# A change to a kernel

A Trainium2 kernel in Tile. Each change is traced through the code before it is run; then its result is given, and at the end why.

## The inputs

From the reference program:

~~~python
D_MODEL = 1024
BATCH = 1
SEQ = 512
DEPTH = 1
N_HEADS_A = 8
N_KV_HEADS_A = 2
HEAD_DIM_A = 64
IDX_HEADS = 8
IDX_DIM = 64
TOPK_MAX = 256
Q_BLOCK = 128
CONV_CH = 512
CONV_WIDTH = 31
N_MEM = 256
MEM_HEADS = 4
MEM_HEAD_DIM = 128
N_BRANCHES = 3
N_GROUPS = 4
EXPERTS_PER_GROUP = 8
N_EXPERTS = N_GROUPS * EXPERTS_PER_GROUP
TOP_K_INNER = 2
D_FF_EXPERT = 256
ROPE_THETA = 10000.0
EPS = 1e-6
SPLIT_SIZES = (
    N_HEADS_A * HEAD_DIM_A,
    N_KV_HEADS_A * HEAD_DIM_A,
    N_KV_HEADS_A * HEAD_DIM_A,
    IDX_HEADS * IDX_DIM,
    IDX_DIM,
    IDX_HEADS,
    2 * CONV_CH,
    MEM_HEADS * MEM_HEAD_DIM,
    N_BRANCHES * D_MODEL,
)
IN_COLS = sum(SPLIT_SIZES)
kernel_name = "hybrid_dsa_conformer_memory_hiermoe"
_drawn_inputs = setup_inputs
def setup_inputs(seed: int = 0) -> dict:
    key = jax.random.key(seed)
    ks = jax.random.split(key, 28)
    f32 = jnp.float32
    L = DEPTH
    def nrm(k, shape, fan_in):
        return jax.random.normal(k, shape, f32) * (fan_in ** -0.5)
    def gain(k, shape):
        return 1.0 + 0.05 * jax.random.normal(k, shape, f32)
    def small(k, shape, s):
        return s * jax.random.normal(k, shape, f32)
    return {
        "x": jax.random.normal(ks[0], (BATCH, SEQ, D_MODEL), f32),
        "mem": jax.random.normal(ks[1], (BATCH, N_MEM, D_MODEL), f32),
        "g_mix": gain(ks[2], (L, D_MODEL)),
        "w_in": nrm(ks[3], (L, D_MODEL, IN_COLS), D_MODEL),
        "b_gate": small(ks[4], (L, N_BRANCHES * D_MODEL), 0.02),
        "g_qa": gain(ks[5], (L, HEAD_DIM_A)),
        "g_ka": gain(ks[6], (L, HEAD_DIM_A)),
        "g_idx_k": gain(ks[7], (L, IDX_DIM)),
        "conv_w": nrm(ks[8], (L, CONV_WIDTH, 1, CONV_CH), CONV_WIDTH),
        "conv_b": small(ks[9], (L, CONV_CH), 0.02),
        "ln_g": gain(ks[10], (L, CONV_CH)),
        "ln_b": small(ks[11], (L, CONV_CH), 0.02),
        "g_mem": gain(ks[12], (L, D_MODEL)),
        "w_mem_kv": nrm(ks[13], (L, D_MODEL, 2 * MEM_HEADS * MEM_HEAD_DIM), D_MODEL),
        "g_qm": gain(ks[14], (L, MEM_HEAD_DIM)),
        "g_km": gain(ks[15], (L, MEM_HEAD_DIM)),
        "w_br_a": nrm(ks[16], (L, N_HEADS_A * HEAD_DIM_A, D_MODEL), N_HEADS_A * HEAD_DIM_A),
        "w_br_b": nrm(ks[17], (L, CONV_CH, D_MODEL), CONV_CH),
        "w_br_m": nrm(ks[18], (L, MEM_HEADS * MEM_HEAD_DIM, D_MODEL), MEM_HEADS * MEM_HEAD_DIM),
        "w_o": nrm(ks[19], (L, D_MODEL, D_MODEL), D_MODEL),
        "g_ffn": gain(ks[20], (L, D_MODEL)),
        "w_rg": nrm(ks[21], (L, D_MODEL, N_GROUPS), D_MODEL),
        "b_rg": small(ks[22], (L, N_GROUPS), 0.01),
        "w_re": nrm(ks[23], (L, D_MODEL, N_EXPERTS), D_MODEL),
        "b_re": small(ks[24], (L, N_EXPERTS), 0.01),
        "w_up": nrm(ks[25], (L, N_EXPERTS, D_MODEL, 2 * D_FF_EXPERT), D_MODEL),
        "w_down": nrm(ks[26], (L, N_EXPERTS, D_FF_EXPERT, D_MODEL), D_FF_EXPERT),
    }
def setup_inputs(seed=0):
    import zlib
    import numpy as np
    out = dict(_drawn_inputs(seed))
    spreads = {}
    factors = {'b_gate': 6.985,
     'g_qa': 3.334,
     'g_ka': 4.107,
     'ln_b': 11.698,
     'g_mem': 3.831,
     'g_qm': 5.763,
     'g_km': 5.743,
     'b_rg': 10.811,
     'b_re': 14.3,
     'conv_b': 6.149,
     'ln_g': 4.329,
     'g_ffn': 3.533}
    for name, (base, spread) in spreads.items():
        noise = np.random.default_rng([zlib.crc32(name.encode()), seed]).standard_normal(out[name].shape)
        drawn = base * np.exp(spread * noise) if base else spread * noise
        out[name] = __import__('jax').numpy.asarray(drawn.astype(out[name].dtype))
    for name, factor in factors.items():
        out[name] = (out[name] * factor).astype(out[name].dtype)
    return out
~~~

## The kernel

This version passes the check below. Parts that the changes do not touch are left out, as marked.

~~~python
from contextlib import ExitStack
import numpy as np
import concourse.bass as bass
import concourse.tile as tile
from concourse import mybir
F32 = mybir.dt.float32
F32R = mybir.dt.float32r
F16 = mybir.dt.float16
BF16 = mybir.dt.bfloat16
I32 = mybir.dt.int32
U32 = mybir.dt.uint32
AF = mybir.ActivationFunctionType
ALU = mybir.AluOpType
AX = mybir.AxisListType
PSUM = bass.MemoryType.PSUM
DRAM = bass.MemoryType.DRAM
P = 128
D = 1024
S = 512
NT = S // P
KD = D // P
NH = 8
HD = 64
CC = 512
CW = 31
NM = 256
MH = 4
NG = 4
EPG = 8
NE = 32
FF = 256
NW = NE // 2
CAP = 64
EPS = 1e-6
BIG = 1.0e30
GONE = -3.0e38
NPRE = 4
JX = 9
def pair(j):
    e = (j // EPG) * 2 * EPG + j % EPG
    return e, e + EPG
TURN = list(range(NPRE, NW)) + list(range(NPRE))
TURN.insert(TURN.index(JX) + 2, NW)
EARLY = [e for j in TURN[:NPRE] for e in pair(j)]
ENGS = (mybir.EngineType.Pool, mybir.EngineType.Activation, mybir.EngineType.PE,
        mybir.EngineType.DVE, mybir.EngineType.SP)
C_OFF = {}
# ... lines 48 to 52 left out
C_KEEP = C_OFF["ident"][0]
C_COLS = _n
S_OFF = {}
# ... lines 56 to 61 left out
S_COLS = _n
W_KEYS = ([(n, c) for c in range(4) for n in ("cg", "ca", "qm")] + [(n, k) for n in ("kv", "wo") for k in range(KD)]
          + [("pj", b, c) for b in range(3) for c in range(4)] + [("gt", b, c) for b in range(3) for c in range(8)]
          + [("rkv", i) for i in range(3)] + [(n, i) for n in ("rqi", "rqa") for i in range(4)])
RING = 3
RING_A = 9
RING_B = 6
SPLIT = 3
RINGS = (("w3", RING_B), ("w1", RING_A), ("ot", 4), ("mg", 4), ("w", RING), ("wh", SPLIT), ("wl", SPLIT), ("xc", 2),
         ("hw", 3), ("hx", 2), ("wg", 1), ("s5", 2))
CONV_LOW = 1500
TOPK_LOW = 900
def build(nc, tc, I, O, dbg=None):
    V, A, G, T, SY = nc.vector, nc.scalar, nc.gpsimd, nc.tensor, nc.sync
    es = ExitStack()
    with es:
        cpool = es.enter_context(tc.tile_pool(name="cpool", bufs=1))
        wpool = es.enter_context(tc.tile_pool(name="wpool", bufs=RING))
        spool = es.enter_context(tc.tile_pool(name="spool", bufs=SPLIT))
        mpool = es.enter_context(tc.tile_pool(name="mpool", bufs=1))
        dpool = es.enter_context(tc.tile_pool(name="dpool", bufs=1, space=DRAM))
        h2d = dpool.tile([S, D], F32, name="h2d")
        def mark(label):
            if dbg and hasattr(dbg, "mark"):
                dbg.mark(label)
        xt0 = [mpool.tile([P, D], F32, name=f"x{t}", tag="mg", bufs=4) for t in range(NT)]
        p1a, p1b, pps = ExitStack(), ExitStack(), ExitStack()
        hp = es.enter_context(tc.tile_pool(name="hp", bufs=1, side="right"))
        bp = p1b.enter_context(tc.tile_pool(name="bp", bufs=1, side="right"))
        gp = p1a.enter_context(tc.tile_pool(name="gp", bufs=1))
        cst = cpool.tile([P, C_KEEP], F32, name="cst")
        csg = gp.tile([P, C_COLS - C_KEEP], F32, name="csg")
        sm = gp.tile([P, S_COLS], F32, name="sm")
        A.dma_start(sm[:, 0:2 * KD], I["sm"][:, 0:2 * KD])
        C = {k: cst[:, a:b] if b <= C_KEEP else csg[:, a - C_KEEP:b - C_KEEP] for k, (a, b) in C_OFF.items()}
        Q = {k: sm[:, a:b] for k, (a, b) in S_OFF.items()}
        ident = C["ident"]
        identr = cpool.tile([P, P], F32R, name="identr")
        tri16 = cpool.tile([P, 2 * P], BF16, name="tri16")
        nhalf = cpool.tile([P, 16], F32, name="nhalf")
        G.memset(nhalf, -0.5)
        def small(name, n, dt=F32, tag="small", bufs=16):
            return cpool.tile([P, n], dt, name=name, tag=tag, bufs=bufs)
        def split_into(wh, wl, w):
            A.copy(wh, w)
            V.tensor_sub(wl, w, wh.bitcast(F32))
        def raw_w(*key):
            w = wpool.tile([P, 1024], F32, name="w", tag="w")
            SY.dma_start(w, I["wp"][W_KEYS.index(key)])
            return w
        def split_w(w, n=1024):
            wh = spool.tile([P, 1024], F32R, name="wh", tag="wh")
            wl = spool.tile([P, 1024], F32R, name="wl", tag="wl")
            split_into(wh[:, :n], wl[:, :n], w[:, :n])
            return wh, wl
        def next_w(*key, n=1024):
            return split_w(raw_w(*key), n)
        def rsqrt(out, src, mul, add):
            V.tensor_scalar(out, src, mul, add, op0=ALU.mult, op1=ALU.add)
            G.tensor_tensor(out, out, nhalf[:, :out.shape[1]], op=ALU.pow)
        def evac_split(hi, lo, ps, scale=None):
            if scale is None:
                A.copy(hi, ps)
                V.tensor_sub(lo, ps, hi.bitcast(F32))
            else:
                A.activation(hi, ps, AF.Copy, scale=scale)
                V.scalar_tensor_tensor(lo, ps, scale, hi.bitcast(F32), op0=ALU.mult, op1=ALU.subtract)
        def mm3(ps, ah, al, bh, bl, first, last):
            T.matmul(ps, ah, bh, start=first, stop=False)
            T.matmul(ps, ah, bl, start=False, stop=False)
            T.matmul(ps, al, bh, start=False, stop=last)
        pp = pps.enter_context(tc.tile_pool(name="pp", bufs=1, space=PSUM))
        def mmt(name="mm"):
            return pp.tile([P, 512], F32, name=name, tag="mm", bufs=3)
        def pvt(name="pv"):
            return pp.tile([P, 512], F32, name=name, tag="pv", bufs=1)
        def sct(name="sc"):
            return pp.tile([P, 512], F32, name=name, tag="sc", bufs=2)
        def trt(dt=F32):
            return pp.tile([P, 512], dt, name="tr", tag="tr", bufs=2)
        BUFS = dict(A=8, B=8, gt=8, y=4, pt=5, ph=2, pl=2, ms=4)
        def g2(tag, name, dt=F32, shape=(P, 512)):
            pool = bp if tag in ("A", "B") else gp
            return pool.tile(list(shape), dt, name=name, tag=tag, bufs=BUFS[tag])
        def h_pairs(name):
            hi, lo = [], []
            for k in range(KD):
                if k >= 3:
                    x2 = hp.tile([P, 1024], F32R, name=f"{name}{k}", tag="hw" if k < 6 else "hx", bufs=3 if k < 6 else 2)
                    hi.append(x2[:, 0:512])
                    lo.append(x2[:, 512:1024])
                    continue
                tags = ("xh", "xl") if k < 2 else ("th", "ah")
                hi.append(hp.tile([P, 512], F32R, name=f"{name}h{k}", tag=tags[0], bufs=2 if k < 2 else 1))
                lo.append(hp.tile([P, 512], F32R, name=f"{name}l{k}", tag=tags[1], bufs=2 if k < 2 else 1))
            return hi, lo
        def ot_pair(name):
            return [[hp.tile([P, 2, S], F32R, name=f"{name}{v}{i}", tag="ot", bufs=4) for i in range(2)] for v in "hl"]
        conv_w = gp.tile([P, 4 * CW], F32, name="conv_wh")
        bgate = gp.tile([P, 24], F32, name="bgate")
        lng = gp.tile([P, 8], F32, name="lng")
        gqk = gp.tile([P, 1], F32, name="gqk")
        b_r = cpool.tile([P, 36], F32, name="b_r")
        gwr = cpool.tile([P, KD * 36], F32, name="gwr")
        def rope_tables(g, name):
            t = gp.tile([P, NT, 4, 32], F32, name=name)
            cos = C["cos"].rearrange("p (t d) -> p t d", t=NT)
            sin = C["sin"].rearrange("p (t d) -> p t d", t=NT)
            g1 = g[:, None, 0:32].to_broadcast([P, NT, 32])
            g2_ = g[:, None, 32:64].to_broadcast([P, NT, 32])
            V.tensor_mul(t[:, :, 0, :], cos, g1)
            V.tensor_mul(t[:, :, 1, :], sin, g2_)
            V.tensor_mul(t[:, :, 2, :], cos, g2_)
            V.tensor_mul(t[:, :, 3, :], sin, g1)
            return t
        def sum_sq(ss, xt, on_act, tag="ms"):
            junk = g2(tag, "junk", BF16, (P, D))
            if on_act:
                A.activation(junk, xt, AF.Square, accum_out=ss)
            else:
                V.tensor_tensor_reduce(junk, xt, xt, scale=1.0, scalar=0.0, op0=ALU.mult, op1=ALU.add, accum_out=ss)
        mark("mem kv")
        kv_raw = [raw_w("kv", 0)]
        mx = [hp.tile([P, D], F32, name=f"m{i}", tag=("hx", "hw")[i // 2], bufs=2 + i // 2) for i in range(4)]
        SY.dma_start(mx[0], I["memt"][0])
        kv_raw.append(raw_w("kv", 1))
        SY.dma_start(mx[1], I["memt"][1])
        SY.dma_start(csg[:, 0:P], I["cst"][:, C_KEEP:C_KEEP + P])
        kv_raw.append(raw_w("kv", 2))
        mh = [g2("A", f"mh{k}", F32R) for k in range(4)]
        ml = [g2("A", f"ml{k}", F32R) for k in range(4)]
# ... lines 193 to 197 left out
        def transpose_x():
            for k in range(KD):
                ps = (trt if k % 2 == 0 else sct)()
                for t in range(NT):
                    T.transpose(ps[:, t * P:(t + 1) * P], xn[2 * t + k // 4][:, (k % 4) * P:(k % 4 + 1) * P], ident)
                evac_split(hh[k], hl[k], ps, Q["g_mix"][:, k:k + 1])
# ... lines 204 to 257 left out
        ident = identr.bitcast(F32)
        def cm_unit(ps, wh, wl, rh=None, rl=None, parts=1):
            rh, rl = rh or hh, rl or hl
            n = len(rh)
            for i in range(parts):
                for a, b in ((wh, rh), (wl, rh), (wh, rl)):
                    for k in range(i * n // parts, (i + 1) * n // parts):
                        T.matmul(ps, a[:, k * P:(k + 1) * P], b[k], start=(a is wh and b is rh and k == 0),
                                 stop=(b is rl and k == n - 1))
        mark("conv")
        U = [gp.tile([P, CW - 1 + S], F32, name=f"u{c}", tag="u", bufs=4) for c in range(4)]
        Y = [None] * 4
        def conv_tap(c, j):
            w = conv_w[:, c * CW + j:c * CW + j + 1]
            if j == 0:
                Y[c] = g2("y", f"y{c}")
                V.tensor_scalar(Y[c], U[c][:, 0:S], w, Q["conv_b"][:, c:c + 1], op0=ALU.mult, op1=ALU.add)
            else:
                V.scalar_tensor_tensor(Y[c], U[c][:, j:j + S], w, Y[c], op0=ALU.mult, op1=ALU.add)
# ... lines 277 to 303 left out
        QM, PM = {}, {}
# ... lines 305 to 344 left out
        def mem_s2(h):
            pts = PM.pop(h)
            pv = pvt("pvm")
            for b in range(2):
                ps = trt()
                for t in range(NT):
                    o = (t % 2) * 256 + b * P
                    T.transpose(ps[:, t * P:(t + 1) * P], pts[t // 2][:, o:o + P], ident)
                ph, pl = g2("ph", "pmh", F32R), g2("pl", "pml", F32R)
                evac_split(ph, pl, ps)
                mm3(pv, vmh[b][:, h * P:(h + 1) * P], vml[b][:, h * P:(h + 1) * P], ph, pl, b == 0, b == 1)
            evac_split(omh[h // 2][:, h % 2, :], oml[h // 2][:, h % 2, :], pv)
        def gate_unit(b, c):
            ps = mmt("gate")
            cm_unit(ps, *next_w("gt", b, c))
            t = g2("gt", "gt")
            A.activation(t, ps, AF.Tanh, scale=0.5, bias=bgate[:, b * 8 + c:b * 8 + c + 1])
            return t
        MG = [None] * 4
        def merged(c):
            if MG[c // 2] is None:
                MG[c // 2] = mpool.tile([P, 1024], F32, name=f"mg{c // 2}", tag="mg", bufs=4)
            return MG[c // 2][:, (c % 2) * 512:(c % 2 + 1) * 512]
        def proj_units(b, gates, oh, ol, post=None):
            for c2 in range(4):
                for i in range(2):
                    c = 2 * c2 + i
                    if len(gates) <= c:
                        gates.append(gate_unit(b, c))
                wh, wl = next_w("pj", b, c2)
                for i in range(2):
                    c = 2 * c2 + i
                    ps = mmt("proj")
                    cm_unit(ps, wh[:, i * 512:(i + 1) * 512], wl[:, i * 512:(i + 1) * 512],
                            [oh[k // 2][:, k % 2, :] for k in range(4)], [ol[k // 2][:, k % 2, :] for k in range(4)], 2)
                    g = gates[c]
                    if MG[c // 2] is None or b == 2:
                        V.scalar_tensor_tensor(merged(c), g, 1.0, ps, op0=ALU.add, op1=ALU.mult)
                    else:
                        V.scalar_tensor_tensor(g, g, 1.0, ps, op0=ALU.add, op1=ALU.mult)
                        V.tensor_add(merged(c), merged(c), g)
# ... lines 386 to 389 left out
        for h in range(MH + 1):
            if h < MH:
                mem_s1(h)
            if h + 1 < MH:
                qm_unit(h + 1)
            elif len(gm) < 4:
                gm.append(gate_unit(2, len(gm)))
            if h >= 1:
                mem_s2(h - 1)
            if len(gm) < 4 and h > 0:
                gm.append(gate_unit(2, len(gm)))
        mark("A proj")
        def tm_group(cols, per, tiles, raws):
            ps = [mmt(f"tm{t}") if i < 3 else pvt(f"tm{t}") for i, t in enumerate(tiles)]
            k = 0
            while k < KD:
                nk = min(per, KD - k)
                wh, wl = next_w(raws, k // per, n=nk * cols)
                for j in range(nk):
                    for i, t in enumerate(tiles):
                        mm3(ps[i][:, 0:cols], hh[k][:, t * P:(t + 1) * P], hl[k][:, t * P:(t + 1) * P],
                            wh[:, j * cols:(j + 1) * cols], wl[:, j * cols:(j + 1) * cols], k == 0, k == KD - 1)
                    k += 1
            out = []
            for i, t in enumerate(tiles):
                r = g2("pt", raws)
                A.copy(r[:, 0:cols], ps[i][:, 0:cols])
                out.append(r)
            return out
        tq = rope_tables(Q["g_qa"], "tq")
# ... lines 420 to 439 left out
        wix = gp.tile([P, 32], F32, name="wix")
# ... lines 441 to 493 left out
        QI = {}
# ... lines 495 to 500 left out
        def idx_scores(t):
            n = (t + 1) * P
            sc = gp.tile([P, CW - 1 + S], F32, name=f"score{t}", tag="u", bufs=4)[:, 0:n]
# ... lines 504 to 519 left out
        def topk(t):
            with tc.high_priority(offset=-TOPK_LOW):
                for r in range(16):
                    v8 = small(f"v8{t}", 8, tag="v8", bufs=4)
                    V.max(v8, sel[t])
                    V.match_replace(sel[t], v8, sel[t], GONE)
                V.tensor_scalar(sel[t], sel[t], GONE * 0.5, -BIG, op0=ALU.is_gt, op1=ALU.mult)
# ... lines 527 to 532 left out
        rsa = gp.tile([P, 32], F32, name="rsa")
        raws = tm_group(512, 2, range(NT), "rqa")
        QA = {}
# ... lines 536 to 577 left out
        PA = {}
# ... lines 579 to 626 left out
        for n in range(len(steps) + 1):
            if n < len(steps):
                a_s1(*steps[n])
            if 0 < n < len(steps):
                ga.append(gate_unit(0, len(ga)))
            if n >= 1:
                a_s2(*steps[n - 1])
        ga.append(gate_unit(0, len(ga)))
        mark("proj A")
        proj_units(0, ga, oah, oal)
# ... lines 637 to 645 left out
        ea = es.enter_context(tc.tile_pool(name="ea", bufs=1, reuse_waits="tile"))
        rp = es.enter_context(tc.tile_pool(name="rp", bufs=1, side="right", reuse_waits="tile"))
        at_pos = {}
        def expert_at(e):
            return nc.values_load(ordi[0:1, e:e + 1], engines=(mybir.EngineType.SP,), min_val=0, max_val=NE - 1,
                                  skip_runtime_bounds_check_because="an index of 32 values")
        def chunk(e, c):
            if e in EARLY:
                return I["we"][e, c]
            if e not in at_pos:
                at_pos[e] = expert_at(e)
            return I["we"][bass.ds(at_pos[e], 1), c].rearrange("o p n -> (o p) n")
        seq = []
        for j, last in zip(TURN + [None], [None] + TURN):
            if j is not None and j != NW:
                seq += [(e, c) for c in range(3) for e in pair(j)]
            if last is not None and last != NW:
                seq += [(e, 4 + f) for f in range(2) for e in pair(last)]
            if j is not None and j != NW:
                seq += [(e, 3) for e in pair(j)]
        pools = dict(ot=hp, hw=hp, hx=hp, w3=rp, xc=rp, w1=ea, w=wpool, wh=spool, wl=spool, s5=ea, wg=ea, mg=mpool)
        slots = [tag for tag, n in RINGS for _ in range(n)]
        bufs = {tag: slots.count(tag) for tag in slots}
        fetched, used = [], [0]
        def fetch(count, behind=None):
            for n in range(len(fetched), min(len(fetched) + count, len(seq))):
                tag = slots[n % len(slots)]
                w = pools[tag].tile([P, 1024], F32, name="we", tag=tag, bufs=bufs[tag])
                if behind is not None and tag == "s5":
                    G.tensor_copy(w[:, 0:1], behind[:, 0:1])
                e, c = seq[n]
                SY.dma_start(w, chunk(e, c))
                fetched.append(w)
        def expert_raw(e, c):
            n = used[0]
            assert seq[n] == (e, c)
            used[0] += 1
            if len(fetched) <= n:
                fetch(n + 1 - len(fetched))
            w, fetched[n] = fetched[n], None
            return w
        def eat(tag, name, bufs=1, dt=F32):
            return ea.tile([P, 1024], dt, name=name, tag=tag, bufs=bufs)
        x_v = I["xt"].rearrange("k p n -> p k n")
        X = []
        for c in range(KD // 2):
            xt = rp.tile([P, 2, S], F32, name=f"xr{c}", tag="xc", bufs=2)
            SY.dma_start(xt, x_v[:, 2 * c:2 * c + 2])
            X.append(xt)
        wo_raw = [raw_w("wo", c) for c in range(KD)]
        gB = eat("wg", "gB")
        A.dma_start(gB, I["gf"].to_broadcast([P, D]))
        out_v = O["out"][0:S, :].rearrange("(t p) d -> p t d", p=P)
        h2d_v = h2d.rearrange("(t p) d -> p t d", p=P)
        fetch(RING_B + RING_A + 4 + 4)
        lg = sct("lg")
        zz = eat("s4a", "zz")
        G.memset(zz[:, 0:148], 0.0)
        T.matmul(lg[:, 0:148], zz[:, 0:P], zz[:, 0:148], start=True, stop=False)
        lists = pvt("lists")
        def back(c, xs):
            ps = trt()
            for t in range(NT):
                T.transpose(ps[:, t * P:(t + 1) * P], xs[:, t * P:(t + 1) * P], ident)
            ys = eat("s5", "x1t", 2)
            if c < KD - 2:
                A.activation(xs[:, 512:1024], ps, AF.Square)
                V.reduce_sum(sqs[:, :, c], xs[:, 512:1024].rearrange("p (t d) -> p t d", t=NT), axis=AX.X)
            A.copy(ys[:, 0:512], ps)
            g = gB[:, None, c * P:(c + 1) * P].to_broadcast([P, NT, P])
            V.tensor_mul(ys[:, 512:1024].rearrange("p (t d) -> p t d", t=NT), ps.rearrange("p (t d) -> p t d", t=NT), g)
            y3 = ys.rearrange("p (s t d) -> p s t d", s=2, t=NT)
            (SY if c >= KD - 2 else A).dma_start(h2d_v[:, :, c * P:(c + 1) * P], y3[:, 1])
            A.dma_start(out_v[:, :, c * P:(c + 1) * P], y3[:, 0])
        sqs = ea.tile([P, NT, KD], F32, name="sqs")
        XS = [None] * KD
        def logits(c):
            xs = XS[c]
            for t in range(NT):
                T.matmul(lg[:, t * 36:(t + 1) * 36], xs[:, t * P:(t + 1) * P], gwr[:, c * 36:(c + 1) * 36],
                         start=False, stop=False)
                if c >= KD - 2:
                    T.matmul(lg[:, 144 + t:145 + t], xs[:, 512 + t * P:512 + (t + 1) * P], C["ones"][:, 0:1],
                             start=False, stop=(c == KD - 1 and t == NT - 1))
            return xs
        for c in range(KD):
            ps = mmt("wo")
            wh, wl = split_w(wo_raw[c])
            for k in range(KD):
                if c >= 1 and k == 4:
                    back(c - 1, logits(c - 1))
                mm3(ps, wh[:, k * P:(k + 1) * P], wl[:, k * P:(k + 1) * P], mgh[k], mgl[k], k == 0, k == KD - 1)
            xs = eat(("s4a", "s4b")[c % 2], "x1c", 1 + c % 2)
            V.tensor_add(xs[:, 0:512], ps, X[c // 2][:, c % 2])
            if c >= KD - 2:
                A.activation(xs[:, 512:1024], xs[:, 0:512], AF.Square)
            XS[c] = xs
        sq7 = small("sq7", NT)
        V.reduce_sum(sq7, sqs[:, :, 0:KD - 2], axis=AX.X)
        V.tensor_scalar(sq7, sq7, 1.0 / D, EPS, op0=ALU.mult, op1=ALU.add)
        xs = logits(KD - 1)
        back(KD - 1, xs)
        def busy_pe(n, x, w=ident):
            junk = mmt("junk")
            for _ in range(n):
                T.matmul(junk, w, x, start=True, stop=True)
        busy_pe(5, xs[:, 512:1024])
        fetch(RING + 2 * SPLIT + 2)
        mark("router")
        scr, taken = eat("wg", "scratch"), [0]
        def r3(name, *dims, at=None, dt=F32):
            n = int(np.prod(dims))
            if at is None:
                at = taken[0]
                taken[0] += n
            assert at + n <= 1024
            t_ = scr[:, at:at + n]
            if dt is not F32:
                t_ = t_.bitcast(dt)
            ax = " ".join(f"a{i}" for i in range(len(dims)))
            return t_, t_.rearrange(f"p ({ax}) -> p {ax}", **{f"a{i}": d_ for i, d_ in enumerate(dims)})
        rs = small("rsx", NT)
        V.scalar_tensor_tensor(rs, lg[:, 144:144 + NT], 1.0 / D, sq7, op0=ALU.mult, op1=ALU.add)
        G.tensor_tensor(rs, rs, nhalf[:, 0:NT], op=ALU.pow)
        _, L = r3("lgs", NT, 36)
# ... lines 771 to 776 left out
        _, pr = r3("pr", NT, NG)
        pm = small("pm", NT)
        V.scalar_tensor_tensor(pr, d4, 0.0, C["pri"][:, None, :].to_broadcast([P, NT, NG]), op0=ALU.is_equal, op1=ALU.mult)
        V.reduce_max(pm, pr, axis=AX.X)
# ... lines 781 to 790 left out
        _, oh = r3("oh", NT, 2, NE)
        V.tensor_tensor(oh, C["iota32"][:, None, None, :].to_broadcast([P, NT, 2, NE]),
                        i8[:, :, 0:2, None].to_broadcast([P, NT, 2, NE]), op=ALU.is_equal)
        i8f2 = cpool.tile([P, NT, 2], F32, name="picks")
        V.tensor_copy(i8f2, i8[:, :, 0:2])
        WS = ea.tile([P, NT * NE], BF16, name="wsum")
        V.tensor_add(WS.rearrange("p (t e) -> p t e", t=NT), oh[:, :, 0, :], oh[:, :, 1, :])
        R = sct("rank")
# ... lines 799 to 801 left out
        V16 = ea.tile([P, 2 * NT, NE], F16, name="slot_tok")
        V.tensor_mul(V16.rearrange("p (t k) e -> p t k e", t=NT), oh,
                     C["tok"][:, :, None, None].to_broadcast([P, NT, 2, NE]))
        SLOT = cpool.tile([P, 2 * NT], F32, name="slot")
        rk_at = taken[0]
        _, rk = r3("rk", NT, 2, NE)
# ... lines 808 to 810 left out
        def one_hot(rt, sl):
            V.tensor_tensor(rt[:, 0:2 * NT * CAP].rearrange("p (i s) -> p i s", s=CAP),
                            C["iota"][:, None, 0:CAP].to_broadcast([P, 2 * NT, CAP]),
                            sl[:, :, None].to_broadcast([P, 2 * NT, CAP]), op=ALU.is_equal)
        def list_mm(ps, rt, val):
            for i in range(2 * NT):
                for h in range(2):
                    T.matmul(ps[h * CAP:(h + 1) * CAP], rt[:, i * CAP:(i + 1) * CAP], val(i, h),
                             start=(i == 0), stop=(i == 2 * NT - 1))
        V16v = V16.rearrange("p n (q h i) -> p n h q i", q=2, h=2)
        def token_lists(ps, rt):
            list_mm(ps[:, 0:NW].rearrange("p (q i) -> p q i", q=2), rt, lambda i, h: V16v[:, i, h])
        def slot_tokens(ps, pool, tag, n=NW):
            idx = pool.tile([P, n], I32, name=tag + "idx")
            V.tensor_scalar_add(idx, ps[:, 0:n], float(S))
            return idx
        def slot_scales(ps, pool, tag, n=NW):
            hr = pool.tile([P, n], F32, name=tag + "hr")
            V.tensor_copy(hr, ps[:, 0:n])
            wt = pool.tile([P, n], F32, name=tag + "wt")
            V.tensor_mul(wt, ps[:, n:2 * n], hr)
            return hr, wt
        RB = eat("s4b", "soh16", 2).bitcast(F16)
        one_hot(RB, SLOT)
        token_lists(lists, RB)
        first = slot_tokens(lists, ea, "f")
# ... lines 837 to 846 left out
        V.reduce_sum(se, e4, axis=AX.X)
        w2 = cpool.tile([P, NT, 2], F32, name="w2")
# ... lines 849 to 854 left out
        eq = es.enter_context(tc.tile_pool(name="eq", bufs=1, space=PSUM, reuse_waits="tile"))
        def ht(tag, name, dt=F32):
            return hp.tile([P, 512], dt, name=name, tag=tag, bufs=2 if tag in ("xh", "xl") else 1)
# ... lines 858 to 860 left out
        def gather(j, ix, col=None):
            col = j if col is None else col
            G.indirect_dma_start(out=xg[j % len(xg)].bitcast(F32), out_offset=None, in_=h2d,
                                 in_offset=bass.IndirectOffsetOnAxis(ap=ix[:, col:col + 1], axis=0),
                                 bounds_check=S - 1, oob_is_err=False)
        XT = {}
        def order_experts():
            k8 = small("k8", 8)
            V.max(k8, key)
            most2, busyf = cpool.tile([P, 16], U32, name="most2"), small("busyf", 2)
            V.max_index(most2[:, 0:8], k8, key)
            V.tensor_copy(busyf[:, 0:1], most2[:, 0:1])
            g2x, gk = small("g2x", 2), small("gk", NE, tag="key", bufs=4)
            V.scalar_tensor_tensor(gk, C["iota32"], busyf[:, 0:1], C["grp"], op0=ALU.is_equal, op1=ALU.mult)
            V.reduce_max(g2x[:, 0:1], gk, axis=AX.X)
            other, k8b = small("other", NE, tag="key", bufs=4), small("k8b", 8)
            V.tensor_scalar(other, C["grp"], g2x[:, 0:1], -1024.0, op0=ALU.is_equal, op1=ALU.mult)
            V.tensor_add(other, other, key)
            V.max(k8b, other)
            V.max_index(most2[:, 8:16], k8b, other)
            V.tensor_copy(busyf[:, 1:2], most2[:, 8:9])
            V.scalar_tensor_tensor(gk, C["iota32"], busyf[:, 1:2], C["grp"], op0=ALU.is_equal, op1=ALU.mult)
            V.reduce_max(g2x[:, 1:2], gk, axis=AX.X)
            turn, dx = small("turn", 2), small("dx", 1)
            V.tensor_scalar(turn[:, 0:1], g2x[:, 0:1], 3.0, None, op0=ALU.is_equal)
            V.tensor_scalar(turn[:, 1:2], g2x[:, 1:2], 2.0, turn[:, 0:1], op0=ALU.is_equal, op1=ALU.max)
            V.tensor_sub(dx, busyf[:, 1:2], busyf[:, 0:1])
            V.tensor_mul(dx, dx, turn[:, 1:2])
            V.tensor_add(H2[:, 0:1], busyf[:, 0:1], dx)
            V.tensor_sub(H2[:, 1:2], busyf[:, 1:2], dx)
            ok, dd = cpool.tile([P, 2], F32, name="stays"), small("dd", 2)
            lk = small("lk", 2 * NE, tag="lk", bufs=1)
            V.tensor_copy(ORD, C["iota32"])
            for h in range(2):
                V.scalar_tensor_tensor(lk[:, h * NE:(h + 1) * NE], C["iota32"], H2[:, h:h + 1], C["late"], op0=ALU.is_equal, op1=ALU.mult)
            V.reduce_max(ok, lk.rearrange("p (h e) -> p h e", h=2), axis=AX.X)
            for h in range(2):
                V.scalar_tensor_tensor(dd[:, h:h + 1], H2[:, h:h + 1], -float(pair(JX)[h]), ok[:, h:h + 1], op0=ALU.add, op1=ALU.mult)
            for h in range(2):
                V.tensor_scalar_mul(lk[:, h * NE:(h + 1) * NE], lk[:, h * NE:(h + 1) * NE], dd[:, h:h + 1])
                V.tensor_sub(ORD, ORD, lk[:, h * NE:(h + 1) * NE])
                x = pair(JX)[h]
                V.tensor_add(ORD[:, x:x + 1], ORD[:, x:x + 1], dd[:, h:h + 1])
            V.tensor_copy(ordi, ORD)
            xr, far = small("xr", 12), small("far", 2)
            V.tensor_scalar(far, ok, C["far"], None, op0=ALU.mult)
            V.scalar_tensor_tensor(far, H2, 6.0 * P, far, op0=ALU.mult, op1=ALU.add)
            for h in range(2):
                V.tensor_scalar(xr[:, 6 * h:6 * h + 6], C["rows"], far[:, h:h + 1], None, op0=ALU.add)
            V.tensor_copy(xrow, xr)
        H2 = cpool.tile([P, 2], F32, name="h2x")
        ORD = cpool.tile([P, NE], F32, name="order")
        ordi = cpool.tile([P, NE], I32, name="ordi")
        xrow = cpool.tile([P, 12], I32, name="xrow")
        VT = ea.tile([P, 2 * NT, 2, NE], F32, name="slot_val")
        VTv = VT.rearrange("p n a (q h i) -> p n h a q i", q=2, h=2)
        def scale_lists(ps, rt):
            list_mm(ps[:, 0:2 * NW].rearrange("p (a q i) -> p a q i", a=2, q=2), rt, lambda i, h: VTv[:, i, h])
        def place():
            oht = hp.tile([P, 512], F32, name="oht", tag="ah", bufs=1)
# ... lines 921 to 926 left out
            lists = eq.tile([P, 512], F32, name="lists2", tag="dn", bufs=2)
# ... lines 928 to 932 left out
            RT = eat("s4b", "soh", 2)
            one_hot(RT, SLOT)
            scales = eq.tile([P, 512], F32, name="scales", tag="dn", bufs=2)
            scale_lists(scales, RT)
            return (midx,) + slot_scales(scales, cpool, "m")
        mxi = cpool.tile([P, NW + 1], I32, name="mxi")
        SLOT2 = cpool.tile([P, 2 * NT], F32, name="slot2")
        def further():
# ... lines 941 to 949 left out
            X16 = cpool.tile([P, 2 * NT, 2], F16, name="xtok")
            V.tensor_mul(X16.rearrange("p (t k) h -> p t k h", t=NT), mk,
                         C["tok"][:, :, None, None].to_broadcast([P, NT, 2, 2]))
            XV = cpool.tile([P, 2 * NT, 2, 2], F32, name="xval")
# ... lines 954 to 956 left out
            XB = eat("s4b", "soh16x", 2).bitcast(F16)
            one_hot(XB, beyond)
            extra = eq.tile([P, FF], F32, name="extra", tag="at", bufs=2)
            list_mm(extra[:, 0:1], XB, lambda i, h: X16[:, i, h:h + 1])
            xl = (slot_tokens(extra, cpool, "x", 1),)
            XR = eat("s4b", "sohx", 2)
            one_hot(XR, beyond)
            extra = eq.tile([P, FF], F32, name="extra2", tag="at", bufs=2)
            list_mm(extra[:, 0:2], XR, lambda i, h: XV[:, i, h, :])
            xl += slot_scales(extra, cpool, "x", 1)
            cn = eq.tile([P, FF], F32, name="count2", tag="at", bufs=2)
# ... lines 968 to 980 left out
        def window_x(j, hold=None):
            xt = [ht("xh", "xt"), ht("xl", "xt")]
            for i in range(2):
                ps = eq.tile([P, 512], F32R, name="xtr", tag="tr", bufs=2)
                for k in range(4):
                    o = (4 * i + k) * P
                    T.transpose(ps[:, k * P:(k + 1) * P], xg[j % len(xg)][:, o:o + P], identr)
                (A.copy if i or j == 0 else V.tensor_copy)(xt[i], ps.bitcast(F32))
            return xt
        acts = ht("th", "acts")
        def activate(ps, lst, j, col=None):
            col = j if col is None else col
            hr, wt = lst[1][:, col:col + 1], lst[2][:, col:col + 1]
            ac = acts[:, (j % 2) * FF:(j % 2 + 1) * FF]
            A.activation(ac, ps[:, 0:FF], AF.Silu, scale=hr)
            V.scalar_tensor_tensor(ac, ps[:, FF:2 * FF], wt, ac, op0=ALU.mult, op1=ALU.mult)
            return ac
        def scatter(j, yp, ix, col=None):
            col = j if col is None else col
            y = eat("s4b", "y", 2)
            A.copy(y[:, 0:512], yp[0])
            V.tensor_copy(y[:, 512:1024], yp[1])
            G.indirect_dma_start(out=O["out"], out_offset=bass.IndirectOffsetOnAxis(ap=ix[:, col:col + 1], axis=0),
                                 in_=y, in_offset=None, bounds_check=S - 1, oob_is_err=False, compute_op=ALU.add)
        def up(xt, c, ws, ps):
            for i in range(2):
                k = 2 * c + i
                o = (k % 4) * P
                for h in range(2):
                    T.matmul(ps[h * CAP:(h + 1) * CAP], xt[k // 4][:, o + h * CAP:o + (h + 1) * CAP],
                             ws[h][:, i * 512:(i + 1) * 512], start=(k == 0), stop=(k == KD - 1))
        def act_t(ac, j):
            pt = eq.tile([P, FF], F32, name="atr", tag="at", bufs=2)
            for f in range(2):
                T.transpose(pt[:, f * P:(f + 1) * P], ac[:, f * P:(f + 1) * P], ident)
            at = acth[:, (j % 2) * FF:(j % 2 + 1) * FF]
            V.tensor_copy(at, pt)
            return at
        def down(at, f, ws, yp):
            for n in range(2):
                for h in range(2):
                    T.matmul(yp[n][h * CAP:(h + 1) * CAP], at[:, f * P + h * CAP:f * P + (h + 1) * CAP],
                             ws[h][:, n * 512:(n + 1) * 512], start=(f == 0), stop=(f == 1))
        def lists_of(b):
            j = TURN[b]
            return (xlist, 0) if j == NW else (mlist, j)
        def fill(b):
            if b <= NW:
                lst, col = ((first,), TURN[b]) if b < NPRE else lists_of(b)
                gather(b, lst[0], col)
        we_rows = I["we"].rearrange("e c p n -> (e c p) n")
        def again(c):
            for h in range(2):
                G.indirect_dma_start(out=kept[c][h], out_offset=None, in_=we_rows,
                                     in_offset=bass.IndirectOffsetOnAxis(ap=xrow[:, 6 * h + c:6 * h + c + 1], axis=0),
                                     bounds_check=NE * 6 * P - 1, oob_is_err=False)
        kept = {}
        def weights(b, c):
            j = TURN[b]
            if j == NW:
                return kept[c]
            ws = [expert_raw(e, c) for e in pair(j)]
            if j == JX:
                kept[c] = ws
            return ws
        def down_all(b):
            yp = [eq.tile([P, 512], F32, name=f"dn{n}", tag="dn", bufs=2) for n in range(2)]
            for f in range(2):
                down(AT[b], f, weights(b, 4 + f), yp)
            if TURN[b] == JX:
                for f in range(2):
                    again(4 + f)
            lst, col = lists_of(b)
            scatter(b, yp, lst[0], col)
        AC, AT = {}, {}
        fill(0)
        fill(1)
        fetch(len(slots) - len(fetched), first)
        XT[0] = window_x(0)
        order_experts()
        fill(2)
        for b in range(NW + 1):
            ps = eq.tile([P, 512], F32, name="up", tag="up", bufs=2)
            for c in range(4):
# ... lines 1065 to 1069 left out
                if c == 2:
                    if b >= 1:
                        AT[b - 1] = act_t(AC.pop(b - 1), b - 1)
                    if b + 1 <= NW:
                        XT[b + 1] = window_x(b + 1)
# ... lines 1075 to 1077 left out
                up(XT[b], c, weights(b, c), ps)
            if TURN[b] == JX:
                for c in range(4):
                    again(c)
            lst, col = lists_of(b)
            AC[b] = activate(ps, lst, b, col)
        AT[NW] = act_t(AC.pop(NW), NW)
        down_all(NW)
        mark("overflow")
        def value(i):
            return nc.values_load(mxi[0:1, i:i + 1], min_val=0, max_val=S,
                                  skip_runtime_bounds_check_because="a count of at most 512 tokens")
        def extra_windows(j, sl):
            ids = [expert_at(e) for e in pair(j)]
            with tc.For_i(0, S // CAP - 1, 1):
                V.tensor_scalar_add(sl, sl, -float(CAP))
                ps = eq.tile([P, 512], F32, name="lists2", tag="tr", bufs=2)
                rb = eat("wg", "soh16o").bitcast(F16)
                one_hot(rb, sl)
                token_lists(ps, rb)
                idx = slot_tokens(ps, ea, "o")
                ro = eat("wg", "soh2")
                ps = eq.tile([P, 512], F32, name="scales2", tag="tr", bufs=2)
                one_hot(ro, sl)
                scale_lists(ps, ro)
                lst = (idx,) + slot_scales(ps, ea, "o")
                gather(j, lst[0])
                xt = window_x(j)
                ps = eq.tile([P, 512], F32, name="up", tag="up", bufs=2)
                def chunks(c):
                    ws = []
                    for e in ids:
                        w = rp.tile([P, 1024], F32, name="w3", tag="w3", bufs=RING_B)
                        SY.dma_start(w, I["we"][bass.ds(e, 1), c].rearrange("o p n -> (o p) n"))
                        ws.append(w)
                    return ws
                for c in range(4):
                    up(xt, c, chunks(c), ps)
                at = act_t(activate(ps, lst, j), j)
                yp = [eq.tile([P, 512], F32, name=f"dn{n}", tag="dn", bufs=2) for n in range(2)]
# ... lines 1118 to 1128 left out
def layout(x, mem, g_mix, w_in, b_gate, g_qa, g_ka, g_idx_k, conv_w, conv_b, ln_g, ln_b, g_mem, w_mem_kv,
           g_qm, g_km, w_br_a, w_br_b, w_br_m, w_o, g_ffn, w_rg, b_rg, w_re, b_re, w_up, w_down):
    f = lambda a: np.ascontiguousarray(np.asarray(a))
    w_in = f(w_in)[0]
    wk = w_in.reshape(KD, P, -1).transpose(1, 0, 2)
    def cm(cols):
        return wk[:, :, cols].reshape(P, 1024)
    ch = {}
    wkv = f(w_mem_kv)[0].reshape(KD, P, 1024)
    wo = f(w_o)[0].reshape(KD, P, 1024).transpose(1, 0, 2)
    for c in range(4):
        ch["cg", c] = cm(slice(1864 + c * P, 1864 + (c + 1) * P))
        ch["ca", c] = cm(slice(1352 + c * P, 1352 + (c + 1) * P))
        ch["qm", c] = cm(slice(2376 + c * P, 2376 + (c + 1) * P))
    for k in range(KD):
        ch["kv", k] = wkv[k]
        ch["wo", k] = wo[:, :, k * P:(k + 1) * P].reshape(P, 1024)
    for b, w in enumerate((w_br_a, w_br_b, w_br_m)):
        w = f(w)[0].reshape(4, P, 4, 2, P).transpose(2, 1, 3, 0, 4)
        for c in range(4):
            ch["pj", b, c] = w[c].reshape(P, 1024)
        for c in range(8):
            ch["gt", b, c] = cm(slice(2888 + b * 1024 + c * P, 2888 + b * 1024 + (c + 1) * P))
    def tm(name, idx, per):
        w = np.concatenate([wk[:, :, a:b] for a, b in idx], axis=2)
        for i, k in enumerate(range(0, KD, per)):
            c = w[:, k:k + per].reshape(P, -1)
            if c.shape[1] < 1024:
                c = np.concatenate([c, np.zeros((P, 1024 - c.shape[1]), np.float32)], axis=1)
            ch[name, i] = c
    tm("rkv", [(512, 640), (1280, 1344), (640, 768), (1344, 1352)], 3)
    tm("rqi", [(768, 1280)], 2)
    tm("rqa", [(0, 512)], 2)
    wp = np.stack([ch[k] for k in W_KEYS])
    up = f(w_up)[0].reshape(NE, 4, 2, P, 512).transpose(0, 1, 3, 2, 4).reshape(NE, 4, P, 1024)
    dn = f(w_down)[0].reshape(NE, 2, P, 1024)
    we = np.ascontiguousarray(np.concatenate([up, dn], axis=1))
    def col(a, n):
        return f(a)[0].reshape(n, P).T
    def row(a):
        a = f(a)[0]
        return np.broadcast_to(a, (P, a.shape[0]))
    cw = f(conv_w)[0][:, 0, :].reshape(CW, 4, P).transpose(2, 1, 0).reshape(P, 4 * CW)
    wr = np.concatenate([f(w_rg)[0], f(w_re)[0]], axis=1).reshape(KD, P, 36).transpose(1, 0, 2).reshape(P, -1)
    parts = dict(g_mix=col(g_mix, KD), g_mem=col(g_mem, KD), b_gate=col(b_gate, 24), conv_b=col(conv_b, 4),
                 ln_g=col(ln_g, 4), ln_b=col(ln_b, 4), g_qm=col(g_qm, 1), g_km=col(g_km, 1), conv_w=cw,
                 g_qa=row(g_qa), g_k=np.concatenate([row(g_ka), row(g_ka), row(g_idx_k)], axis=1),
                 g_ffn=col(g_ffn, KD), b_r=np.concatenate([row(b_rg), row(b_re)], axis=1), w_r=wr, pad=np.zeros((P, 1), np.float32))
    sm = np.ascontiguousarray(np.concatenate([parts[k] for k in S_OFF], axis=1).astype(np.float32))
    x, mem = f(x)[0], f(mem)[0]
    return dict(x=x.reshape(NT, P, D), xt=np.ascontiguousarray(x.T).reshape(KD, P, S), mem=mem.reshape(2, P, D),
                memt=np.ascontiguousarray(mem.T.reshape(2, 4, P, 256).transpose(0, 2, 1, 3)).reshape(2, P, D), wp=wp, we=we, sm=sm,
                gf=f(g_ffn), cst=constants())
def constants():
    p = np.arange(P)
    inv = (10000.0 ** (-np.arange(32) / 32.0)).astype(np.float32)
    ang = (np.arange(S, dtype=np.float32)[:, None] * inv[None, :]).astype(np.float32)
    parts = dict(
        ident=np.eye(P), tri=(p[:, None] < p[None, :]), ones=np.ones((P, P)),
        iota=np.broadcast_to(p[None, :], (P, P)), diag=np.where(p[None, :] <= p[:, None], 0.0, -BIG),
# ... lines 1189 to 1198 left out
def kernel(**inputs):
    import concourse.bacc as bacc
    from concourse.bass_utils import run_bass_kernel_spmd
    arrays = {f"in_{k}": v for k, v in layout(**inputs).items()}
    nc = bacc.Bacc("TRN2", target_bir_lowering=False, num_devices=1)
    I = {k[3:]: nc.dram_tensor(k, v.shape, mybir.dt.from_np(v.dtype), kind="ExternalInput").ap()
         for k, v in arrays.items()}
    O = {"out": nc.dram_tensor("out", (S, D), F32, kind="ExternalOutput").ap()}
    with tile.TileContext(nc) as tc:
        build(nc, tc, I, O)
    r = run_bass_kernel_spmd(nc, [arrays], core_ids=[0])
    return r.results[0]["out"].reshape(1, S, D)
~~~

## The check

Each version is built for the chip and then run in the instruction-level simulator with its race detector on. The run must end, and the outputs must be finite and agree with the reference within bounds. A version can fail by a data race, a semaphore race, a deadlock, NaN or inf, wrong values, a read of memory that it has not written, or a refusal by the build. The simulator fills memory that was never written with NaN and refuses most reads of bytes that still belong to an earlier tile. Tile gives a tile its slot at its first write; tiles of one tag take their slots in the order in which the code first writes them, while other ready work may be reordered; a deadlock over slots is found when the kernel is built. The race detector takes semaphore waits and drains, with what follows from them, as order. Queue order serves between TensorE's matmuls and transposes, except in the row-tile case below; on another engine it does not order a compute instruction's write after an earlier compute instruction's read, whatever the distance. It also counts as data races, when nothing orders them, two engines on one PSUM bank and 32-partition quadrant, reads included; two matmuls from different row tiles of one tiling mode into one bank and quadrant; and two Pool instructions in which different Q7 cores both read or both write the same 16 partitions, the cores being counted from each operand's start partition. A wait on an engine's compute instruction covers its earlier compute instructions. Most reads of SBUF or PSUM bytes last written under another tensor's name are refused, padding included.

## Change 1, to the kernel above

~~~diff
--- before.py
+++ after.py
@@ -64,11 +64,13 @@
           + [("pj", b, c) for b in range(3) for c in range(4)] + [("gt", b, c) for b in range(3) for c in range(8)]
           + [("rkv", i) for i in range(3)] + [(n, i) for n in ("rqi", "rqa") for i in range(4)])
 RING = 3
-RING_A = 9
-RING_B = 6
 SPLIT = 3
-RINGS = (("w3", RING_B), ("w1", RING_A), ("ot", 4), ("mg", 4), ("w", RING), ("wh", SPLIT), ("wl", SPLIT), ("xc", 2),
-         ("hw", 3), ("hx", 2), ("wg", 1), ("s5", 2))
+NFREE = 3
+POOLED = 23
+SLOTS = (["wn"] * NFREE + ["w3"] * 6 + ["w1"] * 6 + ["wx"] * 3 + ["ot"] * 4 + ["mg"] * 4
+         + ["w"] * RING + ["wh", "wl", "xc", "wh", "wl", "wh", "wl"]
+         + ["hw"] * 3 + ["hx"] * 2 + ["xc", "wg", "s5", "s5"])
+AHEAD = 10
 CONV_LOW = 1500
 TOPK_LOW = 900
 def build(nc, tc, I, O, dbg=None):
@@ -158,7 +160,7 @@
         def ot_pair(name):
             return [[hp.tile([P, 2, S], F32R, name=f"{name}{v}{i}", tag="ot", bufs=4) for i in range(2)] for v in "hl"]
         conv_w = gp.tile([P, 4 * CW], F32, name="conv_wh")
-        bgate = gp.tile([P, 24], F32, name="bgate")
+        bgate = cpool.tile([P, 24], F32, name="bgate")
         lng = gp.tile([P, 8], F32, name="lng")
         gqk = gp.tile([P, 1], F32, name="gqk")
         b_r = cpool.tile([P, 36], F32, name="b_r")
@@ -398,6 +400,11 @@
                 mem_s2(h - 1)
             if len(gm) < 4 and h > 0:
                 gm.append(gate_unit(2, len(gm)))
+        first_we = []
+        for i in range(NFREE):
+            w = cpool.tile([P, 1024], F32, name="we", tag="wn", bufs=NFREE)
+            SY.dma_start(w, I["we"][pair(TURN[0])[i % 2], i // 2])
+            first_we.append(w)
         mark("A proj")
         def tm_group(cols, per, tiles, raws):
             ps = [mmt(f"tm{t}") if i < 3 else pvt(f"tm{t}") for i, t in enumerate(tiles)]
@@ -663,10 +670,10 @@
                 seq += [(e, 4 + f) for f in range(2) for e in pair(last)]
             if j is not None and j != NW:
                 seq += [(e, 3) for e in pair(j)]
-        pools = dict(ot=hp, hw=hp, hx=hp, w3=rp, xc=rp, w1=ea, w=wpool, wh=spool, wl=spool, s5=ea, wg=ea, mg=mpool)
-        slots = [tag for tag, n in RINGS for _ in range(n)]
+        pools = dict(wn=cpool, ot=hp, hw=hp, hx=hp, w3=rp, xc=rp, w1=ea, wx=ea, w=wpool, wh=spool, wl=spool, s5=ea, wg=ea, mg=mpool)
+        slots = SLOTS
         bufs = {tag: slots.count(tag) for tag in slots}
-        fetched, used = [], [0]
+        fetched, used = list(first_we), [0]
         def fetch(count, behind=None):
             for n in range(len(fetched), min(len(fetched) + count, len(seq))):
                 tag = slots[n % len(slots)]
@@ -674,7 +681,7 @@
                 if behind is not None and tag == "s5":
                     G.tensor_copy(w[:, 0:1], behind[:, 0:1])
                 e, c = seq[n]
-                SY.dma_start(w, chunk(e, c))
+                (G if n < NFREE + POOLED else SY).dma_start(w, chunk(e, c))
                 fetched.append(w)
         def expert_raw(e, c):
             n = used[0]
@@ -697,17 +704,19 @@
         A.dma_start(gB, I["gf"].to_broadcast([P, D]))
         out_v = O["out"][0:S, :].rearrange("(t p) d -> p t d", p=P)
         h2d_v = h2d.rearrange("(t p) d -> p t d", p=P)
-        fetch(RING_B + RING_A + 4 + 4)
+        fetch(12)
         lg = sct("lg")
         zz = eat("s4a", "zz")
-        G.memset(zz[:, 0:148], 0.0)
+        held = {"s4b": eat("s4b", "x1c", 2), "s5": eat("s5", "x1t", 2)}
+        fetch(POOLED - 12)
+        V.memset(zz[:, 0:148], 0.0)
         T.matmul(lg[:, 0:148], zz[:, 0:P], zz[:, 0:148], start=True, stop=False)
         lists = pvt("lists")
         def back(c, xs):
             ps = trt()
             for t in range(NT):
                 T.transpose(ps[:, t * P:(t + 1) * P], xs[:, t * P:(t + 1) * P], ident)
-            ys = eat("s5", "x1t", 2)
+            ys = held.pop("s5", None) or eat("s5", "x1t", 2)
             if c < KD - 2:
                 A.activation(xs[:, 512:1024], ps, AF.Square)
                 V.reduce_sum(sqs[:, :, c], xs[:, 512:1024].rearrange("p (t d) -> p t d", t=NT), axis=AX.X)
@@ -735,7 +744,7 @@
                 if c >= 1 and k == 4:
                     back(c - 1, logits(c - 1))
                 mm3(ps, wh[:, k * P:(k + 1) * P], wl[:, k * P:(k + 1) * P], mgh[k], mgl[k], k == 0, k == KD - 1)
-            xs = eat(("s4a", "s4b")[c % 2], "x1c", 1 + c % 2)
+            xs = held.pop("s4b") if c == 1 else eat(("s4a", "s4b")[c % 2], "x1c", 1 + c % 2)
             V.tensor_add(xs[:, 0:512], ps, X[c // 2][:, c % 2])
             if c >= KD - 2:
                 A.activation(xs[:, 512:1024], xs[:, 0:512], AF.Square)
@@ -750,7 +759,7 @@
             for _ in range(n):
                 T.matmul(junk, w, x, start=True, stop=True)
         busy_pe(5, xs[:, 512:1024])
-        fetch(RING + 2 * SPLIT + 2)
+        fetch(AHEAD)
         mark("router")
         scr, taken = eat("wg", "scratch"), [0]
         def r3(name, *dims, at=None, dt=F32):
@@ -1055,7 +1064,7 @@
         AC, AT = {}, {}
         fill(0)
         fill(1)
-        fetch(len(slots) - len(fetched), first)
+        fetch(min(len(slots), 2 * (6 * NPRE - 2)) - len(fetched), first)
         XT[0] = window_x(0)
         order_experts()
         fill(2)
@@ -1107,7 +1116,7 @@
                 def chunks(c):
                     ws = []
                     for e in ids:
-                        w = rp.tile([P, 1024], F32, name="w3", tag="w3", bufs=RING_B)
+                        w = rp.tile([P, 1024], F32, name="w3", tag="w3", bufs=6)
                         SY.dma_start(w, I["we"][bass.ds(e, 1), c].rearrange("o p n -> (o p) n"))
                         ws.append(w)
                     return ws
@@ -1200,7 +1209,7 @@
     import concourse.bacc as bacc
     from concourse.bass_utils import run_bass_kernel_spmd
     arrays = {f"in_{k}": v for k, v in layout(**inputs).items()}
-    nc = bacc.Bacc("TRN2", target_bir_lowering=False, num_devices=1)
+    nc = bacc.Bacc("TRN2", target_bir_lowering=False, num_devices=1, dynamic_dma_scratch_size=4096)
     I = {k[3:]: nc.dram_tensor(k, v.shape, mybir.dt.from_np(v.dtype), kind="ExternalInput").ap()
          for k, v in arrays.items()}
     O = {"out": nc.dram_tensor("out", (S, D), F32, kind="ExternalOutput").ap()}
~~~

### Trace

1. The hunks, in order.
 - Constants: RING_A, RING_B and RINGS go. SLOTS (tags `wn`, `w3`, `w1`, `wx`, `ot`, `mg`, `w`, `wh`, `wl`, `xc`, `hw`, `hx`, `wg`, `s5`), NFREE=3, POOLED=23 and AHEAD=10 come.
 - `bgate` moves from `gp` to `cpool`.
 - Three `first_we` tiles, tag `wn` in `cpool`, are loaded on SY before "A proj".
 - `pools`, `slots` and `fetched` are rebuilt. `fetch` issues on G for n < 26, else on SY.
 - The early fetch becomes 12, then two `held` tiles (`s4b`, `s5`), then 11. The `zz` memset moves from G to V.
 - `back` takes the held `s5` tile; the wo loop takes the held `s4b` tile at c == 1.
 - The later fetches become `AHEAD`, then up to `min(len(slots), 44)`.
 - The overflow `w3` gets the literal bufs=6.
 - `dynamic_dma_scratch_size=4096` is passed to Bacc.

2. Do the preloaded tiles hold what `seq` expects? TURN starts 4,5,6,7,8,9,10,16,11, and `pair(4)` is (4, 12). The first entries of `seq` are (4,0), (12,0), (4,1). The preload uses `pair(TURN[0])[i % 2], i // 2`, which gives (4,0), (12,0), (4,1) for i = 0, 1, 2. `fetched = list(first_we)` places them at n = 0..2, and `assert seq[n] == (e, c)` checks only the seq key, which is unchanged. The contents match.

3. Slot map. The counts are 3+6+6+3+4+4+3+7+5+4 = 45. By index: wn 0-2, w3 3-8, w1 9-14, wx 15-17, ot 18-21, mg 22-25, w 26-28, wh/wl/xc/wh/wl/wh/wl 29-35, hw 36-38, hx 39-40, xc 41, wg 42, s5 43-44. `bufs` counts wn 3, w3 6, wh 3, wl 3, xc 2, ot 4, mg 4, hw 3, hx 2, wg 1, s5 2. These equal the bufs of the other users: `raw_w` (3), `split_w` (3), X (xc, 2), `ot_pair` (4), `merged` (4), the h_pairs tiles (3 and 2), x1t (2), scratch (1), and the overflow `w3` (6). Every tag has an entry in `pools`, `wn` and `wx` included.

4. Which n does each fetch cover? `fetch(12)` covers 3..14, `fetch(11)` covers 15..25, `fetch(10)` covers 26..35, and the last covers 36..43. The Pool share n < NFREE + POOLED = 26 is therefore exactly the first two calls.

5. Could a fetch read `ordi` before `order_experts` writes it? Block b=0 has 6+2 = 8 entries and later blocks have 12, so blocks 0..3 end at index 43. The `last` entries inside them belong to blocks 0..2, so all are EARLY. Entry 44 is (8, 0), which is not EARLY and would call `expert_at`. The new limit `min(45, 2 * (6 * 4 - 2)) = 44` stops at 43, before `order_experts()`. A plain `len(slots)` would have crossed it; the min closes this.

6. `s5` at n = 43: `G.tensor_copy(w[:, 0:1], behind[:, 0:1])` writes one column, then SY loads the whole tile. `first` is written by `slot_tokens` before. The second write is on another engine, and Tile tracks the overlap, so a semaphore stands between. Entry 44 is later written by its DMA in full, without the copy; no reader precedes that.

7. `held` tiles: is their slot taken before anyone writes? A tile gets its slot at first write. For `s4b` the first writer is V.tensor_add at c = 1 into xs[:, 0:512]; the next `s4b` tile is made at c = 3. In `s5`, the first writer is `A.copy(ys[:, 0:512], ps)` in `back(0)`, and `held.pop("s5", None) or eat(...)` gives later calls fresh tiles. Columns 512:1024 of xs are written before being read: by `A.activation(xs[:, 512:1024], ps, AF.Square)` in `back` for c < 6, and by the Square in the wo loop for c = 6, 7. The order of first writes per tag is that of the code, and no cycle is seen.

8. zz: `V.memset(zz[:, 0:148], 0.0)` writes what the matmul reads, columns 0:128 and 0:148. Vector may write SBUF, and Tile gives the TensorE wait. zz's tag `s4a` is reused at c = 0 after that matmul.

9. Does Pool stall in a cycle, now that its queue holds 23 loads? They wait for: `w3` and `w1`, `wx` space of closed pools; `ot`, last read in the projections; `mg`, last read where the merge is split into `mgh`, `mgl` (lines left out). All those readers belong to work written before the wo loop. Pool work later in code includes `G.tensor_tensor(rs, ...)`, the gathers and the scatters, and none of them feeds a release the 23 loads need. Moving the zz memset to Vector also takes the TensorE opening matmul off this queue. No cycle is seen.

10. Is Pool legal for these loads? They are plain DRAM to SBUF copies, F32 to F32, with no transpose. The Trainium skill's page on DMA says a DMA issued from GpSimd is software-generated and takes direct copies, so the operand is legal. In descriptors, a 128-partition load puts about 8 data entries plus a completion per side on each engine. With 4096 bytes per partition and 16-byte descriptors, a ring row holds 256 entries, well above the 9 of one DMA; the gathers move 128 rows of 4 KiB, of the same order. How the builder meters the smaller ring the Trainium skill does not say.

11. Space: `wn` adds 3 × 4096 = 12288 bytes to `cpool`. The page on SBUF gives a 16 KiB descriptor scratch; cutting it to 4 KiB returns 12288 bytes. `bgate` moves 96 bytes from `gp` to `cpool`, net zero while `gp` is open, plus 96 bytes or so later. `ea` keeps 6+3 weight tiles against 9. The total cannot be formed from the printed lines, but growth is under a small fraction of a KiB.

12. Why move `bgate`, and does anything break? It is read by `gate_unit`; `cpool` outlives `gp`, so the reads stay valid. Its loader is in unprinted lines that use the name only.

13. Longest lives: JX=9 is block 5, whose chunks sit at 56..61, 66, 67 and 74..77, kept until blocks 7 and 8. A successor of 56 is n = 101; blocks up to 8 consume only up to n = 91. So SY waiting for that slot cannot starve block 7 or 8. The `xc` pair, 31 and 41, recurs as 76 and 86; 76 is kept, and the next in tag after that pair, 121, is used far later. The last trip ends without wanting more slots than freed.

14. `wg`: gB, then scratch, then n = 42, in the code's order with one buffer. The n = 42 load waits for scratch's readers, which run on compute engines; no reader needs SY's later loads before `XT[0]` and block 0, whose entries 0..7 are already issued.

15. Forecast: nothing found fails. The riskiest new access is the fetch before `order_experts`, closed by `min(len(slots), 2 * (6 * NPRE - 2))`. What remains is the builder's handling of the smaller scratch and a slim space margin; a pass is the forecast.

Verdict before the run: it passes the check (chance of passing: 77 in 100).

### Result

The version passed the check.

## Why change 1 passed

A near version read memory that it had not written, or went out of bounds:

~~~text
RuntimeError: Attempt to read data for sbuf tensor ordi_4855 (id: 778) accessed memory that's uninitialized
~~~

From that version to this one:

~~~diff
--- before.py
+++ after.py
@@ -1065,5 +1065,5 @@
         fill(0)
         fill(1)
-        fetch(len(slots) - len(fetched), first)
+        fetch(min(len(slots), 2 * (6 * NPRE - 2)) - len(fetched), first)
         XT[0] = window_x(0)
         order_experts()
~~~

The easiest place to break is the last prefetch, which stands directly before `order_experts()`. `chunk` takes a fixed address for an expert in `EARLY`; for any other it calls `expert_at`, which loads a register from `ordi`. `order_experts` alone writes `ordi`, with `V.tensor_copy(ordi, ORD)`. The deciding rule comes from the code and the message: no chunk outside `EARLY` may be fetched before that call.

`seq` gives 8 entries to the first block and 12 to each of the next three, so entries 0..43 are all early. Entry 44 is the first chunk of `pair(8)`, expert 16, which is not early. `SLOTS` has 45 names, so the near version's `fetch(len(slots) - len(fetched), first)` ran through entry 44 and read `ordi` unwritten, as its message says by name. `min(len(slots), 2 * (6 * NPRE - 2))` gives 44, so the fetch stops at entry 43.

The kernel before the change used the same bare `len(slots)` safely: its `RINGS` sum to 42, under 44. The added slots removed that protection. The smaller descriptor scratch and the Pool-issued loads caused no fault in the simulator; on a chip they are not run.

The trace in hindsight. Step 5 decided it: it set the limit of 44 against 45 slots and named `order_experts` as the writer of `ordi`. Its statement "Entry 44 is (8, 0)" is false: `TURN[4]` is 8, and `pair(8)` is (16, 24), so the entry is (16, 0). Expert 16 is outside `EARLY` too, so the conclusion stands. Its "later blocks have 12" holds for blocks 1 to 3, which is all that the limit needs; block 7 has 4 entries and block 8 has 8. The slot total of 45, the fetch ranges 3..14, 15..25, 26..35 and 36..43, and the kept entries 56..61, 66, 67 and 74..77 recount correctly. Step 10 left open how the builder meters the smaller ring, and step 11 could not form the space total; the pass settles both for the build and simulator only. Step 9 rested partly on left-out lines for the merge's readers, and its list of later Pool work omits the `G.tensor_copy` in `fetch`; that copy writes only the `s5` tile at n = 43, which none of the 23 loads needs.

To carry over. When a change lengthens a prefetch ring, recount how many entries of the fetch order have addresses fixed at build time, and check that no fetch issued before the index table is written goes past them.
